# A change to a kernel

A Trainium2 kernel in raw Bass. Each change is traced through the code before it is run; then its result is given, and at the end why.

## The inputs

From the reference program:

~~~python
D_MODEL = 1024
BATCH = 1
SEQ = 256
DEPTH = 2
DEC_BATCH = 8
DEC_SEQ = 1
PAST_LEN = 256
PAGE_SIZE = 128
N_A_LAYERS = DEPTH // 2
N_B_LAYERS = DEPTH - N_A_LAYERS
N_DENSE = (DEPTH + 1) // 2
N_MOE = DEPTH // 2
GLA_HEADS = 4
GLA_KEY_DIM = D_MODEL // 2
GLA_VAL_DIM = D_MODEL
GLA_DK = GLA_KEY_DIM // GLA_HEADS
GLA_DV = GLA_VAL_DIM // GLA_HEADS
GLA_GATE_RANK = 16
GLA_GATE_NORM = 16.0
GLA_CHUNK = 64
GLA_IN_DIM = 2 * GLA_KEY_DIM + 2 * GLA_VAL_DIM + GLA_GATE_RANK
SB_HEADS = 16
SB_HEAD_DIM = D_MODEL // SB_HEADS
SB_QBLOCK = 128
SB_BIAS_INIT = -7.0
D_FF = 2816
N_EXPERTS = 8
TOP_K = 2
D_FF_EXPERT = 3584
EPS = 1e-6
kernel_name = "yoco_gla_stickbreaking_adaln_decoder_step"
~~~

The reference program's inputs, by name, type and shape:

~~~text
x_prompt: float32 [1, 256, 1024]
x_sample: float32 [8, 1, 1024]
cache_k: float32 [20, 128, 16, 64]
cache_v: float32 [20, 128, 16, 64]
state_gla: float32 [1, 8, 4, 128, 256]
page_table: int32 [8, 2]
c_prompt: float32 [1, 1024]
c_sample: float32 [8, 1024]
ada_w: float32 [2, 1024, 6144]
ada_b: float32 [2, 6144]
norm_mix: float32 [2, 1024]
norm_ffn: float32 [2, 1024]
gla_w_in: float32 [1, 1024, 3088]
gla_w_gate2: float32 [1, 16, 512]
gla_b_gate: float32 [1, 512]
gla_norm: float32 [1, 256]
gla_w_out: float32 [1, 1024, 1024]
kv_norm: float32 [1024]
kv_ada_w: float32 [1024, 2048]
kv_ada_b: float32 [2048]
kv_w: float32 [1024, 2048]
sb_w_q: float32 [1, 1024, 1024]
sb_b: float32 [1, 16]
sb_w_out: float32 [1, 1024, 1024]
ffn_w_gate_up: float32 [1, 1024, 5632]
ffn_w_down: float32 [1, 2816, 1024]
moe_w_router: float32 [1, 1024, 8]
moe_b_router: float32 [1, 8]
moe_w_gate_up: float32 [1, 8, 1024, 7168]
moe_w_down: float32 [1, 8, 3584, 1024]
final_norm: float32 [1024]
final_ada_w: float32 [1024, 2048]
final_ada_b: float32 [2048]
~~~

## The kernel

This version passes the check below. Parts that the changes do not touch are left out, as marked.

~~~python
from contextlib import ExitStack
import concourse.bass as bass
from concourse import mybir
ALU = mybir.AluOpType
ACT = mybir.ActivationFunctionType
AX = mybir.AxisListType
F32 = mybir.dt.float32
F32R = mybir.dt.float32r
U32 = mybir.dt.uint32
I32 = mybir.dt.int32
P = 128
D = 1024
KC = D // P
TP = 256
NB = 8
T = TP + NB
TT = 3
TOK = [P, P, NB]
NC9 = 1 + NB
STRIP = 32
STRIPS = P // STRIP
GH, DK, DV, C = 4, 128, 256, 64
# ... lines 23 to 25 left out
SH, SD = 16, 64
PAGES = 2
FF, FE, NE = 2816, 3584, 8
FFC, FEC = FF // P, FE // P
DOWN_ROWS = -(-FFC // KC)
# ... lines 31 to 34 left out
RING = 3
UNITS = 4
QUART = 1024
# ... lines 38 to 46 stand in the diff
IN_OF = {MIX0: IN_GLA, FFN0: IN_FFN, MIX1: IN_Q, KV: IN_KV}
SHORT, SHORT_IN = list(IN_OF), list(IN_OF.values())
LONG_NO = {MIX0: 0, FFN1: 1, FINAL: 2}
ROOT_NO = {MIX0: 0, FFN0: 1, MIX1: 2, FFN1: 3, FINAL: 4}
SHIFT = {MIX0: 0, FFN0: 24, KV: 96, MIX1: 48, FFN1: 72, FINAL: 112}
SCALE = {MIX0: 8, FFN0: 32, KV: 104, MIX1: 56, FFN1: 80, FINAL: 120}
GAIN = {MIX0: 0, FFN0: 16, KV: 32, MIX1: 8, FFN1: 24, FINAL: 40}
GATE = {MIX0: 16, FFN0: 40, MIX1: 64, FFN1: 88}
# ... lines 55 to 61 left out
ADA_BANKS = [[banks for start, banks in ADA_GROUPS if start <= i][-1][i % 2] for i in range(len(ADA_ORDER))]
# ... lines 63 to 73 left out
SLOT_AT, BEFORE = [], []
for tile in STREAM:
    SLOT_AT.append(SLOT_AT[TILE_AT[STAYS[tile]]] if tile in STAYS else (SLOT_AT[-1] + 1) % RING if SLOT_AT else 0)
    BEFORE.append(max((n for n, s in enumerate(SLOT_AT[:-1]) if s == SLOT_AT[-1]), default=None))
# ... lines 78 to 91 stand in the diff
UNIT_AT = {t: 4 * n for n, t in enumerate(SPLIT)}
# ... lines 93 to 108 left out
def build(nc, A, O, cap=CAP):
    y_prompt, y_sample, k_prompt, v_prompt, gla_prompt, k_sample, v_sample, gla_sample = O
    ctx = ExitStack()
    with ctx:
        def sb(name, shape, dt=F32):
            return ctx.enter_context(nc.sbuf_tensor(name, shape, dt))
        def sem(name):
            return ctx.enter_context(nc.semaphore(name))
# ... lines 117 to 119 left out
        stage = ExitStack()
# ... lines 121 to 123 left out
        stage = ExitStack()
        e_ring = [stage.enter_context(nc.sbuf_tensor(f"e_ring{i}", [P, TILE], F32)) for i in range(2)]
# ... lines 126 to 139 left out
        ident = sb("ident", [P, P])
        ones = sb("ones", [P, P])
        neg_after = sb("neg_after", [P, P])
        before = sb("before", [P, P])
# ... lines 144 to 152 left out
        psum = ctx.enter_context(nc.psum_tensor("psum", [P, 8 * 512], F32))
        pb = [psum[:, i * 512:(i + 1) * 512] for i in range(8)]
        stages = ctx.enter_context(ExitStack())
        def st_sb(stage, name, shape, dt=F32):
            return stage.enter_context(nc.sbuf_tensor(name, shape, dt))
        hh = st_sb(stages, "hh", [P, KC, T], F32R)
        hl = st_sb(stages, "hl", [P, KC, T], F32R)
        stage = ExitStack()
# ... lines 161 to 163 left out
        def piece(at, shape, work=work):
# ... lines 165 to 173 left out
        crow, at = piece(0, [NC9, D])
        csilu, at = piece(at, [NC9, D])
        at = 0
        la, at = piece(at, [P, GH, T])
# ... lines 178 to 182 left out
        cum, at = piece(at, [P, 32, HALF])
        qd, at = piece(at, [P, 32, HALF])
        kd, at = piece(at, [P, 32, HALF])
        qo, at = piece(at, [P, 16, HALF])
        ko, at = piece(at, [P, 16, HALF])
        qe, at = piece(at, [P, GH, TP])
        dec, at = piece(at, [P, 16])
# ... lines 190 to 192 left out
        rT, at = piece(at, [GR, T])
        ktok, at = piece(at, [P, 2, GH * DK])
        st, at = piece(at, [P, 8, C])
# ... lines 196 to 199 left out
        k_rows, at = piece(at, [P, NB, DK])
        restart, _ = piece(at, [P, TP])
        rows_kv, at = piece(at, [P, 3 * P])
        ss_o, at = piece(at, [P, 2 * GH + 1])
# ... lines 204 to 211 left out
        stage = ExitStack()
# ... lines 213 to 217 left out
        stage = ExitStack()
        kvq = st_sb(stage, "kvq", [P, 24, T])
        work3 = st_sb(stage, "work3", [P, WORK3])
        kvtok, at = piece(0, [P, TT, 2 * D], work3)
        q_row, at = piece(at, [P, D], work3)
        q_rows = [h[:].rearrange("p k t -> p (k t)")[:, i * D:(i + 1) * D] for i in range(2)] + [q_row]
        p_buf, at = piece(at, [P, 2, 2, 384], work3)
        l_buf, at = piece(at, [P, 2, 2, 384], work3)
        zs, at = piece(at, [P, PAGES, NB, STRIP], work3)
        ls, at = piece(at, [P, PAGES, NB, SH], work3)
        own_v, at = piece(at, [P, 8, SD], work3)
        qs_tok, at = piece(at, [NB, D], work3)
        own, at = piece(at, [P, 8], work3)
        sel_own, at = piece(at, [P, STRIPS], work3)
# ... lines 232 to 244 left out
        stage = ExitStack()
# ... lines 246 to 267 left out
        e_ring += [st_sb(stage, "e_ring2", [P, TILE])] + [ring[slot] for slot in OLD_SLOTS]
        gathered = ExitStack()
        x_tok = st_sb(gathered, "x_tok", [P, 2, D])
# ... lines 271 to 280 stand in the diff
        square_sum = st_sb(gathered, "square_sum", [P, 2])
        squares_s = st_sb(gathered, "squares_s", [P, NB])
        gathered.close()
        last_kept = y_g[0:KC, 0:3 * P]
        back = [ring[0][:, t * 2 * D:(t + 1) * 2 * D].rearrange("p (c d) -> p c d", c=2) for t in range(2)]
# ... lines 286 to 292 stand in the diff
        stage.close()
        def sel(b):
            return ident[0:NB, b:b + 1].to_broadcast([NB, P])
        S = {}
# ... lines 297 to 318 left out
              "tile_used", "xe_turned", "xe_act_kept", "xe_dve_kept", "gate_up_kept", "e_silu", "turned",
# ... lines 320 to 343 left out
        lands, count = [], [0] * RING
# ... lines 345 to 347 left out
        e_loaded = new_loaded + [loaded[slot] for slot in OLD_SLOTS]
        E_LAND0 = [16 * 2, 16 * TT, 1] + [count[slot] for slot in OLD_SLOTS]
# ... lines 350 to 357 left out
        def quarter(raw, kind, j, ks=4):
# ... lines 359 to 363 left out
        def unit(v, kind, n, ks=4):
# ... lines 365 to 382 left out
        def landed(eng, kind, i):
# ... lines 384 to 394 stand in the diff
        def rows(w, lo, n, c0=0, c1=D):
            return w[lo:lo + n * P, c0:c1].rearrange("(k p) c -> p k c", p=P)
        @block.sync
        def _(eng):
# ... lines 399 to 401 left out
            for n, (kind, i) in enumerate(STREAM):
                dst, landing = ring[SLOT_AT[n]], loaded[SLOT_AT[n]]
# ... lines 404 to 409 left out
                if kind in ("k_cache", "v_cache"):
                    cache = A["cache_k" if kind == "k_cache" else "cache_v"].rearrange("n s h d -> n s (h d)")
                    for j in range(4):
                        b, page = 2 * i + j // 2, j % 2
                        eng.dma_start(dst[:, j * D:(j + 1) * D], cache[pages[b, page]]).then_inc(landing, 16)
                    continue
                c = i * 512
                if kind == "ada":
# ... lines 418 to 420 left out
                    eng.dma_start(cols8(dst), rows(w, 0, KC, c, c + 512)).then_inc(landing, 16)
# ... lines 422 to 426 left out
                elif kind == "ffn_down":
                    half, r = i // DOWN_ROWS, i % DOWN_ROWS
                    k = chunks_of(kind, i)
                    eng.dma_start(cols8(dst)[:, 0:k, :], rows(A["ffn_w_down"][0], r * D, k, half * 512,
                                                              half * 512 + 512)).then_inc(landing, 16)
                else:
                    w = {"gla_in": A["gla_w_in"][0], "gla_out": A["gla_w_out"][0], "kv": A["kv_w"],
                         "sb_q": A["sb_w_q"][0], "sb_out": A["sb_w_out"][0]}[kind]
# ... lines 435 to 454 stand in the diff
                if j >= E_RING - RING:
# ... lines 456 to 470 stand in the diff
            eng.memset(ones[:], 1.0).then_inc(S["consts"], 1)
            eng.memset(ident[:], 0.0).then_inc(S["consts"], 1)
            eng.memset(neg_ones[:], -1.0).then_inc(S["consts"], 1)
            eng.wait_ge(S["consts"], 3)
            eng.affine_select(out=ident[:], in_=ident[:], compare_op=ALU.not_equal, fill=1.0, base=0,
# ... lines 476 to 512 left out
            src = A["state_gla"][0].rearrange("b h k v -> b k h v")
            dst = gla_sample[0].rearrange("b h k v -> b k h v")
# ... lines 515 to 533 left out
            for g in range(STRIPS):
                lo, at0 = g * STRIP, g % 2 * 2 + g // 2
# ... lines 536 to 568 left out
            def expert_rows(e):
                eng.indirect_dma_start(xe_rows[:], None, h_rows,
# ... lines 571 to 579 stand in the diff
            eng.wait_ge(S["most_ready"], 1)
            busiest = eng.value_load(most[0:1, 0:1], min_val=0, max_val=T)
            with eng.If(busiest <= cap):
# ... lines 583 to 585 left out
                eng.wait_ge(S["rows_placed"], 5)
                eng.wait_ge(S["xe_turned"], 2)
                expert_rows(1)
                eng.nop().then_inc(S["y_kept_free"], 1)
                for e in range(NE):
# ... lines 591 to 593 left out
                    eng.wait_ge(S["y_e_kept"], e + 1)
                    send_outputs(expert_out[e * CAP:(e + 1) * CAP, :], y_e)
                    eng.wait_ge(S["y_g_kept"], e + 1)
                    send_outputs(expert_gated[e * CAP:(e + 1) * CAP, :], y_g)
                    eng.wait_ge(S["y_e_sent"], 64 * (e + 1))
                    if e < NE - 1:
                        eng.nop().then_inc(S["y_kept_free"], 1)
                eng.wait_ge(S["tile_used"], NE * PER_E)
# ... lines 602 to 616 left out
        def _(eng):
# ... lines 618 to 702 left out
            def free_bank(n):
                if n >= 4:
                    who, value = empt[n - 4]
# ... lines 706 to 919 left out
            def later_sums(g):
# ... lines 921 to 925 left out
                for a in range(2):
                    last = eng.matmul(pb[2 * (g % 2) + a][:, 256:384], neg_ones[:], lg[:, a, P:2 * P], start=False, stop=True,
                                      skip_group_check=True)
                last.then_inc(S["rc_done"], 1)
            def values(g):
# ... lines 931 to 933 left out
                to = [pb[4][a * SD:(a + 1) * SD, 0:TP] for a in range(2)]
# ... lines 935 to 1021 left out
            for t in range(TT):
                n = TOK[t]
                to = pb[5][0:n, t * NE:(t + 1) * NE]
# ... lines 1025 to 1037 left out
            eng.wait_ge(S["rows_placed"], 1)
# ... lines 1039 to 1041 left out
            for lo, hi, value in ((1, 4, 3), (4, NE, 4)):
                eng.wait_ge(S["rows_placed"], value)
# ... lines 1044 to 1049 left out
            with eng.If(busiest <= cap):
                eng.wait_ge(S["last_gains"], 1)
                for n, row in enumerate((mod[:, GATE[FFN1]:GATE[FFN1] + KC, 0], gain[:, FINAL, :, 0],
# ... lines 1053 to 1130 stand in the diff
                    t, a = i // 2, i % 2
                    for j in range(4):
                        last = eng.transpose(pb[i][:, j * P:(j + 1) * P], x[:, 4 * a + j, t * P:(t + 1) * P], ident[:])
# ... lines 1134 to 1147 left out
            with eng.Else():
                eng.wait_ge(S["expert_rows"], 16)
                eng.wait_ge(S["down_kept"], 1)
                for t in range(TT):
                    n = TOK[t]
                    last = eng.transpose(pb[4][0:NE, t * P:t * P + n], gate_tok[0:n, t, :], ident[0:n, 0:n])
                last.then_inc(S["gateT_done"], 1)
                eng.wait_ge(S["gateT_kept"], 1)
                for e in range(NE):
# ... lines 1157 to 1194 stand in the diff
                    if i == 0:
# ... lines 1196 to 1203 left out
        def _(eng):
# ... lines 1205 to 1209 left out
            def split(m, late=False):
# ... lines 1211 to 1213 left out
                ks = chunks_of(kind, i)
# ... lines 1215 to 1468 left out
            eng.copy(lg8[:], pb[4][0:NE, 0:T]).then_inc(S["lg_kept"], 1)
            def keep_h_tok(i):
                t, a = i // 2, i % 2
                eng.wait_ge(S["h_tok_turned"], i + 1)
                eng.copy(h_tok[0:TOK[t], t, a * 512:(a + 1) * 512], pb[6 + i % 2][0:TOK[t], :]).then_inc(S["h_tok_kept"], 1)
# ... lines 1474 to 1486 left out
            eng.preload_act_table_set("silu_and_others")
# ... lines 1488 to 1520 stand in the diff
                    eng.copy(x_tok[:, i // 2, i % 2 * 512:(i % 2 + 1) * 512], pb[i]).then_inc(S["once_kept"], 1)
# ... lines 1522 to 1536 left out
                link(eng.copy(y_e[0:NB, :], psum[0:NB, 5 * 512:7 * 512]))
                eng.dma_start(y_sample.rearrange("b s d -> (b s) d"), y_e[0:NB, :]).then_inc(S["y_stored"], 16)
            with eng.Else():
                eng.wait_ge(S["gateT_done"], 1)
                eng.copy(gateT[:], pb[4][0:NE, 0:T]).then_inc(S["gateT_kept"], 1)
# ... lines 1542 to 1551 stand in the diff
                    t, a = i // 2, i % 2
                    eng.wait_ge(S["y_turned"], i + 1)
                    eng.copy(ytok[0:TOK[t], t, a * 512:(a + 1) * 512], pb[4 + i % 2][0:TOK[t], :]).then_inc(S["y_kept"], 1)
        @block.vector
        def _(eng):
# ... lines 1557 to 1561 left out
            def split(m, late=False):
# ... lines 1563 to 1565 left out
                ks = chunks_of(kind, i)
# ... lines 1567 to 1569 left out
                eng.tensor_tensor(unit(w_lo, kind, m, ks), quarter(slot(kind, i), kind, m % 4, ks),
                                  unit(w_hi, kind, m, ks), ALU.subtract).then_inc(S["lo_ready"], 1)
# ... lines 1572 to 1578 left out
            def ada_add(i):
                o = ADA_ORDER[i]
                eng.wait_ge(S["ada_turned"], i + 1)
                to, got = mod[:, 4 * o:4 * o + 4, :], pb[ADA_BANKS[i]].rearrange("p (k g c) -> p k c g", k=4, c=STRIP)
# ... lines 1583 to 1604 left out
            def gain_half(a):
                ks = slice(4 * a, 4 * a + 4)
# ... lines 1607 to 1684 left out
            def add_to_x(got, k, gate, parted, value):
                xs, ts = x[:, k, TP:T], tmp8[:, k, :]
                eng.scalar_tensor_tensor(x[:, k, 0:TP], got[:, 0:TP], mod[:, gate + k, 0:1], x[:, k, 0:TP], ALU.mult, ALU.add)
                eng.tensor_tensor(ts, got[:, TP:T], mod[:, gate + k, 1:NC9], ALU.mult).then_inc(parted, 1)
                eng.wait_ge(parted, value)
                return eng.tensor_tensor(xs, xs, ts, ALU.add)
# ... lines 1691 to 1981 left out
            eng.tensor_copy(row_from[0:CAP, 0:1], pb[4][0:CAP, 0:1]).then_inc(S["rows_placed"], 1)
# ... lines 1983 to 1992 left out
            with eng.If(busiest <= cap):
# ... lines 1994 to 2004 left out
                link(eng.tensor_scalar(slot_sum[:], slot_sum[:], ELSEWHERE, None, ALU.add))
# ... lines 2006 to 2040 stand in the diff
                    link(eng.scalar_tensor_tensor(x_tok[:, t, :], back[t][:, 0, :], w1[:, t:t + 1], x_tok[:, t, :], ALU.mult, ALU.add))
# ... lines 2042 to 2063 left out
            with eng.Else():
                steps[0] = branched
                eng.tensor_tensor(gate_tok[:], hit[:], per_expert(w1[:, 0:TT]), ALU.mult)
# ... lines 2067 to 2093 stand in the diff
         (1, NB, GH, DK, DV)]
def kernel(**inputs):
# ... lines 2096 to 2105 left out
    outs = [nc.dram_tensor(f"out_{i}", s, F32, kind="ExternalOutput").ap() for i, s in enumerate(_OUTS)]
# ... lines 2107 to 2109 left out
~~~

## The check

Each version is built for the chip and then run in the instruction-level simulator with its race detector on. The run must end, and the outputs must be finite and agree with the reference within bounds. A version can fail by a data race, a semaphore race, a deadlock, NaN or inf, wrong values, a read of memory that it has not written, or a refusal by the build. The simulator fills memory that was never written with NaN and refuses most reads of bytes that still belong to an earlier tile.

## Change 1, to the kernel above

~~~diff
--- before.py
+++ after.py
@@ -38,9 +38,8 @@
 AHEAD = UNITS - 1
 CAP = 96
 ROUNDS = 3
-FULL, REST = 256, 128
+OUT = D // (ROUNDS + 1)
 E_RING = 6
-PAIR = 2
 TILE = 4096
 MIX0, FFN0, MIX1, KV, FFN1, FINAL = range(6)
 IN_GLA, IN_GLA_OUT, IN_FFN, IN_Q, IN_KV, IN_SB_OUT = range(6)
@@ -78,14 +77,14 @@
 BASE = SLOT_AT[-1] + 1
 OLD_SLOTS = [(BASE + j) % RING for j in range(RING)]
 LAST_IN = [max(n for n, s in enumerate(SLOT_AT) if s == slot) for slot in OLD_SLOTS]
-PER_E = 21
-PER_BODY = PAIR * PER_E
-UP_TILES = 14
-GROUPS = ((0, 4, FULL), (4, 4, FULL), (8, 4, FULL), (12, 2, REST))
-GROUP_CHUNKS = (8, 8, 8, 4)
-CHUNK0 = (0, 8, 16, 24)
-TURN_AT = {4: 0, 8: 1, 12: 2, 14: 3}
-ROWS_TURN_AT = 18
+HALVES = ((0, 512), (2048, 384))
+HALF_TILES = 4
+UP_TILES = 4 * HALF_TILES
+DOWN_CHUNKS = (4, 4, 4, 4, 3, 3, 3, 3)
+PER_E = UP_TILES + len(DOWN_CHUNKS)
+CHUNKS = ((0, 8), (8, 8), (16, 12))
+TURN_AT = {9: 0, 11: 1, 17: 2}
+ROWS_TURN_AT = 21
 WORK = 13 * 1024 + 96
 WORK3 = WORK - 3 * P - SH
 SPLIT = [t for t in STREAM if t[0] not in ("k_cache", "v_cache", "ada")]
@@ -271,10 +270,12 @@
         row_bc = st_sb(gathered, "row_bc", [P, 3, D])
         xe_rows = st_sb(gathered, "xe_rows", [CAP, D])
         xe = st_sb(gathered, "xe", [P, KC, CAP])
-        picks = st_sb(gathered, "picks", [P, NE * TT, CAP], F32R)
+        routing = ExitStack()
+        picks = st_sb(routing, "picks", [P, NE * TT, CAP], F32R)
+        routing.close()
         at = st_sb(gathered, "at", [P, FEC, CAP])
-        silu_e = st_sb(gathered, "silu_e", [P, ROUNDS * FULL])
-        act_e = st_sb(gathered, "act_e", [P, ROUNDS * FULL])
+        silu_e = st_sb(gathered, "silu_e", [P, ROUNDS * 512])
+        act_e = st_sb(gathered, "act_e", [P, ROUNDS * 512])
         y_e = st_sb(gathered, "y_e", [P, D])
         y_g = st_sb(gathered, "y_g", [P, D])
         gate_s = st_sb(gathered, "gate_s", [NB, 2, NB])
@@ -286,7 +287,6 @@
         back.append(ring[1][:, 0:2 * D].rearrange("p (c d) -> p c d", c=2))
         gate_bc = st_sb(stage, "gate_bc", [P, NE, T])
         gateT = st_sb(stage, "gateT", [NE, T])
-        silu_m = st_sb(stage, "silu_m", [P, 2, T])
         gated = st_sb(stage, "gated", [P, 2, T])
         act_m = st_sb(stage, "act_m", [P, FEC, T])
         ytok = st_sb(stage, "ytok", [P, TT, D])
@@ -384,11 +384,9 @@
             n = TILE_AT[kind, i]
             eng.wait_ge(loaded[SLOT_AT[n]], lands[n])
         def expert_landed(eng, it, j):
-            n = j % E_RING
-            eng.wait_ge(e_loaded[n], it * (PER_BODY // E_RING * 16) + (E_LAND0[n] + 16 * (j // E_RING + 1)))
+            eng.wait_ge(e_loaded[j % E_RING], it * (PER_E // E_RING * 16) + (E_LAND0[j % E_RING] + 16 * (j // E_RING + 1)))
         def expert_cols(j, k, lo, n):
-            i = j % PER_E
-            width = 512 if i in (12, 13) else D
+            width = 4 * HALVES[j // (2 * HALF_TILES)][1] if j < UP_TILES else D
             return e_ring[j % E_RING][:, k * width + lo:k * width + lo + n]
         def cols8(tile, n=512):
             return tile[:, 0:KC * n].rearrange("p (k c) -> p k c", k=KC)
@@ -435,20 +433,20 @@
                     eng.dma_start(cols8(dst), rows(w, 0, KC, c, c + 512)).then_inc(landing, 16)
             up, down = A["moe_w_gate_up"][0], A["moe_w_down"][0]
             def load(j, it):
-                e, i = j // PER_E, j % PER_E
-                dst = e_ring[j % E_RING]
-                expert = it * PAIR + e
-                if i < 12:
-                    s, half = i % 4 // 2, i % 2
-                    c = s * FE + i // 4 * D
-                    src = up[expert, half * 512:(half + 1) * 512, c:c + D].rearrange("(k p) c -> p k c", p=P)
-                elif i < UP_TILES:
-                    c = (i - 12) * FE + 3 * D
-                    return cols8(dst), up[expert, :, c:c + 512].rearrange("(k p) c -> p k c", p=P)
+                expert, i = it + j // PER_E, j % PER_E
+                if i < UP_TILES:
+                    lo, width = HALVES[i // (2 * HALF_TILES)]
+                    s, k = i % (2 * HALF_TILES) // HALF_TILES, i % HALF_TILES * 2
+                    n = 2
+                    c = s * FE + lo
+                    src = up[expert, k * P:(k + n) * P, c:c + 4 * width]
                 else:
-                    lo = (i - UP_TILES) * 512
-                    src = down[expert, lo:lo + 512, :].rearrange("(k p) c -> p k c", p=P)
-                return dst[:].rearrange("p (k c) -> p k c", k=4), src
+                    n = DOWN_CHUNKS[i - UP_TILES]
+                    lo = sum(DOWN_CHUNKS[:i - UP_TILES]) * P
+                    width = OUT
+                    src = down[expert, lo:lo + n * P, :]
+                return (e_ring[j % E_RING][:, 0:n * 4 * width].rearrange("p (k c) -> p k c", k=n),
+                        src.rearrange("(k p) c -> p k c", p=P))
             eng.wait_ge(S["kv_stored"], 16 * 6)
             eng.wait_ge(S["unit_used"], NU)
             for j in range(E_RING):
@@ -456,15 +454,15 @@
                     eng.wait_ge(*read_out(*STREAM[LAST_IN[j - (E_RING - RING)]]))
                 to, src = load(j, 0)
                 eng.dma_start(to, src).then_inc(e_loaded[j], 16)
-            with eng.Fori(0, NE // PAIR - 1) as it:
-                for j in range(E_RING, PER_BODY + E_RING):
+            with eng.Fori(0, NE - 1) as it:
+                for j in range(E_RING, PER_E + E_RING):
                     to, src = load(j, it)
-                    value = eng.snap(it * PER_BODY + (j - E_RING + 1))
+                    value = eng.snap(it * PER_E + (j - E_RING + 1))
                     eng.wait_ge(S["tile_used"], value)
                     eng.dma_start(to, src).then_inc(e_loaded[j % E_RING], 16)
-            for j in range(E_RING, PER_BODY):
-                to, src = load(j, NE // PAIR - 1)
-                eng.wait_ge(S["tile_used"], (NE // PAIR - 1) * PER_BODY + (j - E_RING + 1))
+            for j in range(E_RING, PER_E):
+                to, src = load(j, NE - 1)
+                eng.wait_ge(S["tile_used"], (NE - 1) * PER_E + (j - E_RING + 1))
                 eng.dma_start(to, src).then_inc(e_loaded[j % E_RING], 16)
         @block.gpsimd
         def _(eng):
@@ -571,9 +569,9 @@
                                        bass.IndirectOffsetOnAxis(row_from[0:CAP, e:e + 1], 0)).then_inc(S["expert_rows"], 16)
             def send_outputs(to, of):
                 to = to[:, :]
-                strip = of[CAP:P, 0:ROUNDS * FULL].rearrange("p (r c) -> p r c", r=ROUNDS)
-                eng.dma_start(to[:, 0:ROUNDS * FULL], of[0:CAP, 0:ROUNDS * FULL]).then_inc(S["y_e_sent"], 16)
-                eng.dma_start(to[:, ROUNDS * FULL:D].rearrange("(r p) c -> p r c", p=STRIP), strip).then_inc(S["y_e_sent"], 16)
+                strip = of[CAP:P, 0:ROUNDS * OUT].rearrange("p (r c) -> p r c", r=ROUNDS)
+                eng.dma_start(to[:, 0:ROUNDS * OUT], of[0:CAP, 0:ROUNDS * OUT]).then_inc(S["y_e_sent"], 16)
+                eng.dma_start(to[:, ROUNDS * OUT:D].rearrange("(r p) c -> p r c", p=STRIP), strip).then_inc(S["y_e_sent"], 16)
             eng.wait_ge(S["h_rows_sent"], 16 * TT)
             eng.wait_ge(S["rows_placed"], 2)
             expert_rows(0)
@@ -1053,78 +1051,80 @@
                                          mod[:, SHIFT[FINAL]:SHIFT[FINAL] + KC, 0])):
                     last = eng.transpose(pb[2][0:KC, n * P:(n + 1) * P], row, ident[:])
                 last.then_inc(S["once_turned"], 1)
-                def turn_rows():
+                def turn_rows(bank0):
                     for a in range(2):
                         for k in range(4):
-                            last = eng.transpose(pb[a][:, k * CAP:(k + 1) * CAP], xe_rows[:, (4 * a + k) * P:(4 * a + k + 1) * P],
+                            last = eng.transpose(pb[bank0 + a][:, k * CAP:(k + 1) * CAP], xe_rows[:, (4 * a + k) * P:(4 * a + k + 1) * P],
                                                  ident[0:CAP, 0:CAP])
                         last.then_inc(S["xe_turned"], 1)
-                def turn(g):
-                    bank0, width = 3 * (g % 2), GROUPS[g][2]
-                    for c in range(GROUP_CHUNKS[g]):
-                        r, lo = c * P // width, c * P % width
-                        to = pb[bank0 + c // 4][:, c % 4 * CAP:(c % 4 + 1) * CAP]
+                def turn(part):
+                    lo, n = CHUNKS[part]
+                    bank0 = 0 if part == 2 else 6
+                    base, width = HALVES[lo // 16]
+                    for c in range(lo, lo + n):
+                        r, at0 = divmod(c * P - base, width)
+                        to = pb[bank0 + (c - lo) // 4][:, (c - lo) % 4 * CAP:((c - lo) % 4 + 1) * CAP]
                         if r < ROUNDS:
-                            last = eng.transpose(to, act_e[0:CAP, r * width + lo:r * width + lo + P], ident[0:CAP, 0:CAP])
+                            last = eng.transpose(to, act_e[0:CAP, r * width + at0:r * width + at0 + P], ident[0:CAP, 0:CAP])
                             continue
                         for s in range(ROUNDS):
-                            last = eng.transpose(to[:, s * STRIP:(s + 1) * STRIP], act_e[CAP:P, s * width + lo:s * width + lo + P],
+                            last = eng.transpose(to[:, s * STRIP:(s + 1) * STRIP], act_e[CAP:P, s * width + at0:s * width + at0 + P],
                                                  ident[CAP:P, CAP:P])
                     last.then_inc(S["turned"], 1)
                 def rounds(outs, tokens, j, k, width, first, stop, opens=(0, 1, 2)):
                     for r in range(ROUNDS):
                         start = first and r in opens
                         w, rest = expert_cols(j, k, r * width, width), expert_cols(j, k, ROUNDS * width, width)
-                        eng.matmul(outs[r][0:64, :], tokens[:, 0:64], w, start=start, stop=stop, skip_group_check=True)
-                        eng.matmul(outs[r][64:CAP, :], tokens[:, 64:CAP], w, start=start, stop=stop, skip_group_check=True)
+                        for g in range(ROUNDS):
+                            strip = slice(g * STRIP, (g + 1) * STRIP)
+                            eng.matmul(outs[r][strip, :], tokens[:, strip], w, start=start, stop=stop, skip_group_check=True)
                         last = eng.matmul(outs[r][CAP:P, :], tokens[:, r * STRIP:(r + 1) * STRIP], rest, start=start, stop=stop,
                                           skip_group_check=True)
                     return last
-                down_outs = [psum[:, (6 * 512 + r * FULL):(6 * 512 + (r + 1) * FULL)] for r in range(ROUNDS)]
+                down_outs = [psum[:, 6 * 512 + r * OUT:6 * 512 + (r + 1) * OUT] for r in range(ROUNDS)]
                 eng.wait_ge(S["expert_rows"], 16)
-                turn_rows()
+                turn_rows(6)
                 eng.wait_ge(S["once_kept"], 1)
-                with eng.Fori(0, NE // PAIR) as it:
-                    for e in range(PAIR):
-                        def of(per, n):
-                            return it * (PAIR * per) + (e * per + n)
-                        eng.wait_ge(S["xe_act_kept"], of(1, 1))
-                        eng.wait_ge(S["xe_dve_kept"], of(1, 1))
-                        for i in range(PER_E):
-                            j = e * PER_E + i
-                            if i < UP_TILES:
-                                g = min(i // 4, 3)
-                                first, n_tiles, width = GROUPS[g]
-                                if i == first and g == 1:
-                                    eng.wait_ge(S["rows_placed"], 5)
-                                if i == first and g >= 2:
-                                    eng.wait_ge(S["at_act_kept"], of(4, g - 1))
-                                    eng.wait_ge(S["at_dve_kept"], of(3, g - 1))
-                                expert_landed(eng, it, j)
-                                s = (i - first) * 2 // n_tiles
-                                outs = [pb[3 * (g % 2) + r][:, s * FULL:s * FULL + width] for r in range(ROUNDS)]
-                                ks = range(KC) if n_tiles == 2 else range((i - first) % 2 * 4, (i - first) % 2 * 4 + 4)
-                                for n, k in enumerate(ks):
-                                    last = rounds(outs, xe[:, k, :], j, n, width, k == 0, k == KC - 1)
-                            else:
-                                i0 = i - UP_TILES
-                                if i0 == 0:
-                                    eng.wait_ge(S["y_kept_free"], of(1, 1))
-                                    eng.wait_ge(S["at_act_kept"], of(4, 3))
-                                    eng.wait_ge(S["at_dve_kept"], of(3, 3))
-                                if i0 == 6:
-                                    eng.wait_ge(S["at_act_kept"], of(4, 4))
-                                expert_landed(eng, it, j)
-                                for k in range(4):
-                                    c = 4 * i0 + k
-                                    last = rounds(down_outs, at[:, c, :], j, k, FULL, c == 0, c == FEC - 1, opens=(0, 2))
-                            last.then_inc(S["tile_used"], 1)
-                            if i in TURN_AT:
-                                eng.wait_ge(S["gate_up_kept"], of(4, TURN_AT[i] + 1))
-                                turn(TURN_AT[i])
-                            if i == ROWS_TURN_AT:
-                                eng.wait_ge(S["expert_rows"], it * (PAIR * 16) + (e * 16 + 32))
-                                turn_rows()
+                for e in range(NE):
+                    eng.wait_ge(S["xe_act_kept"], e + 1)
+                    eng.wait_ge(S["xe_dve_kept"], e + 1)
+                    for j in range(PER_E):
+                        if j < UP_TILES:
+                            half, s, tile = j // (2 * HALF_TILES), j % (2 * HALF_TILES) // HALF_TILES, j % HALF_TILES
+                            if tile == 0 and s == 0 and e + half >= 1:
+                                eng.wait_ge(S["e_silu"], 2 * e + half)
+                            if tile == 0 and s == 1 and e + half >= 1:
+                                eng.wait_ge(S["gate_up_kept"], 2 * e + half)
+                            if tile == 0 and s == 1 and e + half == 0:
+                                eng.wait_ge(S["rows_placed"], 5)
+                            expert_landed(eng, e, j)
+                            width = HALVES[half][1]
+                            outs = [pb[3 * s + r][:, 0:width] for r in range(ROUNDS)]
+                            for n in range(2):
+                                k = 2 * tile + n
+                                last = rounds(outs, xe[:, k, :], j, n, width, k == 0, k == KC - 1)
+                        else:
+                            i = j - UP_TILES
+                            if i in (0, 4):
+                                eng.wait_ge(S["at_act_kept"], 3 * e + 2 + i // 4)
+                                eng.wait_ge(S["at_dve_kept"], 3 * e + 2 + i // 4)
+                            expert_landed(eng, e, j)
+                            for k in range(DOWN_CHUNKS[i]):
+                                c = sum(DOWN_CHUNKS[:i]) + k
+                                last = rounds(down_outs, at[:, c, :], j, k, OUT, c == 0, c == FEC - 1, opens=(0, 2))
+                        last.then_inc(S["tile_used"], 1)
+                        if j in TURN_AT:
+                            part = TURN_AT[j]
+                            eng.wait_ge(S["gate_up_kept"], 2 * e + 1 + part // 2)
+                            if part == 0 and e >= 1:
+                                eng.wait_ge(S["y_e_kept"], e)
+                            if part == 1:
+                                eng.wait_ge(S["at_act_kept"], 3 * e + 1)
+                                eng.wait_ge(S["at_dve_kept"], 3 * e + 1)
+                            turn(part)
+                        if j == ROWS_TURN_AT:
+                            eng.wait_ge(S["expert_rows"], 16 * (e + 2))
+                            turn_rows(3)
                 eng.wait_ge(S["xe_act_kept"], NE + 1)
                 eng.wait_ge(S["xe_dve_kept"], NE + 1)
                 for i in range(4):
@@ -1157,38 +1157,34 @@
                     if e >= 2:
                         eng.wait_ge(S["gbc_kept"], e - 1)
                     eng.matmul(pb[6 + e % 2][:, 0:T], sel(e), gateT[:], start=True, stop=True).then_inc(S["gbc_done"], 1)
-                with eng.Fori(0, NE // PAIR) as it:
-                    for e in range(PAIR):
-                        def of(per, n):
-                            return it * (PAIR * per) + (e * per + n)
-                        for n in range(FEC):
-                            g = n // 8
-                            first, n_tiles, width = GROUPS[g]
-                            if n % 8 == 0:
-                                for i in range(first, first + n_tiles):
-                                    expert_landed(eng, it, e * PER_E + i)
+                with eng.Fori(0, NE) as it:
+                    for part in range(4):
+                        half, s = part // 2, part % 2
+                        tiles = range(part * HALF_TILES, (part + 1) * HALF_TILES)
+                        for j in tiles:
+                            expert_landed(eng, it, j)
+                        lo, n_chunks = ((0, 16), (16, 12))[half]
+                        for n in range(lo, lo + n_chunks):
                             if n >= 2:
-                                eng.wait_ge(S["pair_kept"], of(FEC, n - 1))
+                                eng.wait_ge(S["pair_kept" if s else "pair_silu"], it * FEC + (n - 1))
                             else:
-                                eng.wait_ge(S["down_kept"], of(56, 1))
-                            for s in range(2):
-                                for k in range(KC):
-                                    i = first + s * n_tiles // 2 + (k // 4 if n_tiles == 4 else 0)
-                                    w = expert_cols(e * PER_E + i, k % 4 if n_tiles == 4 else k, n % 8 * P, P)
-                                    last = eng.matmul(pb[2 * (n % 2) + s][:, 0:T], w, h[:, k, :], start=k == 0, stop=k == KC - 1)
-                                last.then_inc(S["gate_half_done" if s == 0 else "pair_done"], 1)
-                        eng.wait_ge(S["pair_kept"], of(FEC, FEC))
-                        for i in range(7):
-                            j = e * PER_E + UP_TILES + i
-                            expert_landed(eng, it, j)
-                            for dc in range(8):
-                                n = 8 * i + dc
-                                if n >= 4:
-                                    eng.wait_ge(S["down_kept"], of(56, n - 2))
-                                for k in range(4):
-                                    last = eng.matmul(pb[n % 4][:, 0:T], expert_cols(j, k, dc * P, P), act_m[:, 4 * i + k, :],
-                                                      start=k == 0, stop=k == 3)
-                                last.then_inc(S["down_done"], 1)
+                                eng.wait_ge(S["down_kept"], it * 64 + 1)
+                            for k in range(KC):
+                                last = eng.matmul(pb[2 * s + n % 2][:, 0:T], expert_cols(tiles[k // 2], k % 2, (n - lo) * P, P),
+                                                  h[:, k, :], start=k == 0, stop=k == KC - 1)
+                            last.then_inc(S["pair_done" if s else "gate_half_done"], 1)
+                    eng.wait_ge(S["pair_kept"], it * FEC + FEC)
+                    for i in range(8):
+                        j, c0 = UP_TILES + i, sum(DOWN_CHUNKS[:i])
+                        expert_landed(eng, it, j)
+                        for dc in range(8):
+                            n = 8 * i + dc
+                            if n >= 4:
+                                eng.wait_ge(S["down_kept"], it * 64 + (n - 2))
+                            for k in range(DOWN_CHUNKS[i]):
+                                last = eng.matmul(pb[n % 4][:, 0:T], expert_cols(j, k, dc * P, P), act_m[:, c0 + k, :],
+                                                  start=k == 0, stop=k == DOWN_CHUNKS[i] - 1)
+                            last.then_inc(S["down_done"], 1)
                 sum_squares(FINAL)
                 for i in range(2 * TT):
                     t, a = i // 2, i % 2
@@ -1488,33 +1484,35 @@
             eng.wait_ge(S["most_ready"], 1)
             busiest = eng.value_load(most[0:1, 0:1], min_val=0, max_val=T)
             with eng.If(busiest <= cap):
-                def keep_rows(count):
+                def keep_rows(count, bank=3):
                     eng.wait_ge(S["xe_turned"], count)
-                    eng.copy(xe[:, 0:4, :], pb[0][:, 0:4 * CAP].rearrange("p (k c) -> p k c", k=4)).then_inc(S["xe_act_kept"], 1)
+                    eng.copy(xe[:, 0:4, :], pb[bank][:, 0:4 * CAP].rearrange("p (k c) -> p k c", k=4)).then_inc(S["xe_act_kept"], 1)
                 eng.wait_ge(S["once_turned"], 1)
                 eng.copy(last_kept, pb[2][0:KC, 0:3 * P]).then_inc(S["once_kept"], 1)
                 eng.wait_ge(S["once_kept"], 1)
                 eng.dma_start(last_rows.rearrange("n (k p) -> k n p", p=P),
                               last_kept.rearrange("k (n p) -> k n p", n=3)).then_inc(S["last_sent"], 16)
-                keep_rows(1)
-                with eng.Fori(0, NE // PAIR) as it:
-                    for e in range(PAIR):
-                        def of(per, n):
-                            return it * (PAIR * per) + (e * per + n)
-                        for g, (first, n_tiles, width) in enumerate(GROUPS):
-                            eng.wait_ge(S["tile_used"], of(PER_E, first + n_tiles))
-                            if g >= 1:
-                                eng.wait_ge(S["gate_up_kept"], of(4, g))
-                            gates = psum[:, 3 * (g % 2) * 512:3 * (g % 2 + 1) * 512].rearrange("p (r c) -> p r c", r=ROUNDS)
-                            eng.activation(silu_e[:, 0:ROUNDS * width].rearrange("p (r c) -> p r c", r=ROUNDS), gates[:, :, 0:width],
-                                           ACT.Silu).then_inc(S["e_silu"], 1)
-                            eng.wait_ge(S["turned"], of(4, g + 1))
-                            eng.copy(at[:, CHUNK0[g]:CHUNK0[g] + 4, :], pb[3 * (g % 2)][:, 0:4 * CAP]
-                                     .rearrange("p (k c) -> p k c", k=4)).then_inc(S["at_act_kept"], 1)
-                        keep_rows(of(2, 3))
-                        eng.wait_ge(S["tile_used"], of(PER_E, PER_E))
-                        eng.wait_ge(S["y_kept_free"], of(1, 1))
-                        eng.copy(y_e[:, 0:ROUNDS * FULL], psum[:, 6 * 512:6 * 512 + ROUNDS * FULL]).then_inc(S["y_e_kept"], 1)
+                keep_rows(1, 6)
+                def keep_turned(bank, lo):
+                    return eng.copy(at[:, lo:lo + 4, :], pb[bank][:, 0:4 * CAP].rearrange("p (k c) -> p k c", k=4))
+                with eng.Fori(0, NE) as it:
+                    for half in range(2):
+                        width = HALVES[half][1]
+                        eng.wait_ge(S["tile_used"], it * PER_E + (half * 2 + 1) * HALF_TILES)
+                        if half == 1:
+                            eng.wait_ge(S["gate_up_kept"], it * 2 + 1)
+                        eng.activation(silu_e[:, 0:ROUNDS * width].rearrange("p (r c) -> p r c", r=ROUNDS),
+                                       psum[:, 0:ROUNDS * 512].rearrange("p (r c) -> p r c", r=ROUNDS)[:, :, 0:width],
+                                       ACT.Silu).then_inc(S["e_silu"], 1)
+                        for part in ((0, 1), (2,))[half]:
+                            eng.wait_ge(S["turned"], it * 3 + (part + 1))
+                            if part == 2:
+                                keep_turned(2, 24)
+                            keep_turned((6, 6, 0)[part], CHUNKS[part][0]).then_inc(S["at_act_kept"], 1)
+                    keep_rows(it * 2 + 3)
+                    eng.wait_ge(S["tile_used"], it * PER_E + PER_E)
+                    eng.wait_ge(S["y_kept_free"], it + 1)
+                    eng.copy(y_e[:, 0:ROUNDS * OUT], psum[:, 6 * 512:6 * 512 + ROUNDS * OUT]).then_inc(S["y_e_kept"], 1)
                 eng.preload_act_table_set("sqrt_and_others")
                 for i in range(4):
                     eng.wait_ge(S["once_turned"], i + 2)
@@ -1542,10 +1540,12 @@
                 for e in range(NE):
                     eng.wait_ge(S["gbc_done"], e + 1)
                     eng.copy(gate_bc[:, e, :], pb[6 + e % 2][:, 0:T]).then_inc(S["gbc_kept"], 1)
-                with eng.Fori(0, NE // PAIR) as it:
-                    for n in range(PAIR * FEC):
-                        eng.wait_ge(S["gate_half_done"], it * (PAIR * FEC) + (n + 1))
-                        eng.activation(silu_m[:, n % 2, :], pb[2 * (n % 2)][:, 0:T], ACT.Silu).then_inc(S["pair_silu"], 1)
+                with eng.Fori(0, NE) as it:
+                    for n in range(FEC):
+                        if n == 0:
+                            eng.wait_ge(S["down_kept"], it * 64 + 1)
+                        eng.wait_ge(S["gate_half_done"], it * FEC + (n + 1))
+                        eng.activation(act_m[:, n, :], pb[n % 2][:, 0:T], ACT.Silu).then_inc(S["pair_silu"], 1)
                 eng.wait_ge(S["experts_done"], 1)
                 norm(FINAL, splits=False)
                 for i in range(6):
@@ -2006,35 +2006,34 @@
                 eng.tensor_copy(row_back[:], slot_sum[:])
                 eng.wait_ge(S["rows_found"], 2)
                 eng.tensor_copy(row_from[0:CAP, 1:NE], pb[3][0:CAP, 2:2 * NE].rearrange("p (e n) -> p e n", n=2)[:, :, 0]).then_inc(S["rows_placed"], 1)
-                def keep_rows(count):
+                def keep_rows(count, bank=4):
                     eng.wait_ge(S["xe_turned"], count)
-                    eng.tensor_copy(xe[:, 4:KC, :], pb[1][:, 0:4 * CAP].rearrange("p (k c) -> p k c", k=4)).then_inc(S["xe_dve_kept"], 1)
+                    eng.tensor_copy(xe[:, 4:KC, :], pb[bank][:, 0:4 * CAP].rearrange("p (k c) -> p k c", k=4)).then_inc(S["xe_dve_kept"], 1)
                 def gate_rows():
-                    most_cols = ROUNDS * FULL
+                    most_cols = ROUNDS * OUT
                     eng.tensor_tensor(y_g[0:CAP, 0:most_cols], y_e[0:CAP, 0:most_cols], row_bc[0:CAP, 0, 0:most_cols], ALU.mult)
                     strip = [v[CAP:P, 0:most_cols].rearrange("p (r c) -> p r c", r=ROUNDS) for v in (y_g, y_e)]
                     return eng.tensor_tensor(strip[0], strip[1], row_bc[CAP:P, 0, most_cols:D].unsqueeze(1)
-                                             .to_broadcast([STRIP, ROUNDS, FULL]), ALU.mult)
-                keep_rows(2)
+                                             .to_broadcast([STRIP, ROUNDS, OUT]), ALU.mult)
+                keep_rows(2, 7)
                 eng.wait_ge(S["last_spread"], 48)
-                with eng.Fori(0, NE // PAIR) as it:
-                    for e in range(PAIR):
-                        def of(per, n):
-                            return it * (PAIR * per) + (e * per + n)
-                        for g, (first, n_tiles, width) in enumerate(GROUPS):
-                            eng.wait_ge(S["tile_used"], of(PER_E, first + n_tiles))
-                            eng.wait_ge(S["e_silu"], of(4, g + 1))
-                            ups = psum[:, 3 * (g % 2) * 512:3 * (g % 2 + 1) * 512].rearrange("p (r c) -> p r c", r=ROUNDS)
-                            by_round = lambda v: v[:, 0:ROUNDS * width].rearrange("p (r c) -> p r c", r=ROUNDS)
-                            eng.tensor_tensor(by_round(act_e), by_round(silu_e), ups[:, :, FULL:FULL + width],
-                                              ALU.mult).then_inc(S["gate_up_kept"], 1)
-                            if GROUP_CHUNKS[g] > 4:
-                                eng.wait_ge(S["turned"], of(4, g + 1))
-                                eng.tensor_copy(at[:, CHUNK0[g] + 4:CHUNK0[g] + 8, :], pb[3 * (g % 2) + 1][:, 0:4 * CAP]
-                                                .rearrange("p (k c) -> p k c", k=4)).then_inc(S["at_dve_kept"], 1)
-                        keep_rows(of(2, 4))
-                        eng.wait_ge(S["y_e_kept"], of(1, 1))
-                        gate_rows().then_inc(S["y_g_kept"], 1)
+                with eng.Fori(0, NE) as it:
+                    for half in range(2):
+                        width = HALVES[half][1]
+                        by_round = lambda v: v[:, 0:ROUNDS * width].rearrange("p (r c) -> p r c", r=ROUNDS)
+                        eng.wait_ge(S["tile_used"], it * PER_E + (half + 1) * 2 * HALF_TILES)
+                        eng.wait_ge(S["e_silu"], it * 2 + (half + 1))
+                        eng.tensor_tensor(by_round(act_e), by_round(silu_e),
+                                          psum[:, 3 * 512:6 * 512].rearrange("p (r c) -> p r c", r=ROUNDS)[:, :, 0:width],
+                                          ALU.mult).then_inc(S["gate_up_kept"], 1)
+                        for part in ((0, 1), (2,))[half]:
+                            eng.wait_ge(S["turned"], it * 3 + (part + 1))
+                            lo = CHUNKS[part][0] + 4
+                            eng.tensor_copy(at[:, lo:lo + 4, :], pb[(7, 7, 1)[part]][:, 0:4 * CAP]
+                                            .rearrange("p (k c) -> p k c", k=4)).then_inc(S["at_dve_kept"], 1)
+                    keep_rows(it * 2 + 4)
+                    eng.wait_ge(S["y_e_kept"], it + 1)
+                    gate_rows().then_inc(S["y_g_kept"], 1)
                 for t in range(2):
                     eng.wait_ge(S[f"y_back{t}"], 32)
                     eng.wait_ge(S["once_kept"], 5)
@@ -2067,27 +2066,27 @@
                 link(eng.tensor_tensor(slot_of_hit[:, 0, :, :], hit2[:], per_expert(w2[:, 0:TT]), ALU.mult))
                 eng.tensor_tensor(gate_tok[:], gate_tok[:], slot_of_hit[:, 0, :, :], ALU.add).then_inc(S["down_kept"], 1)
                 eng.wait_ge(S["gbc_kept"], NE)
-                with eng.Fori(0, NE // PAIR) as it:
-                    for e in range(PAIR):
-                        def of(per, n):
-                            return it * (PAIR * per) + (e * per + n)
-                        for n in range(FEC):
-                            eng.wait_ge(S["pair_done"], of(FEC, n + 1))
-                            eng.tensor_tensor(gated[:, n % 2, :], pb[2 * (n % 2) + 1][:, 0:T], gate_bc[:, it * PAIR + e, :],
-                                              ALU.mult).then_inc(S["gated_ready"], 1)
-                            eng.wait_ge(S["gated_ready"], of(FEC, n + 1))
-                            eng.wait_ge(S["pair_silu"], of(FEC, n + 1))
-                            eng.tensor_tensor(act_m[:, n, :], silu_m[:, n % 2, :], gated[:, n % 2, :],
-                                              ALU.mult).then_inc(S["pair_kept"], 1)
-                            if n % 8 == 7 or n == FEC - 1:
-                                eng.nop().then_inc(S["tile_used"], GROUPS[n // 8][1])
-                        for n in range(56):
-                            eng.wait_ge(S["down_done"], of(56, n + 1))
-                            eng.wait_ge(S["down_kept"], of(56, n + 1))
-                            add_to_x(pb[n % 4], n % 8, GATE[FFN1], S["down_part"], of(56, n + 1)).then_inc(S["down_kept"], 1)
-                            if n % 8 == 7:
-                                eng.nop().then_inc(S["tile_used"], 1)
-                eng.wait_ge(S["down_kept"], NE * 56 + 1)
+                with eng.Fori(0, NE) as it:
+                    for n in range(FEC):
+                        if n in (0, 16):
+                            eng.wait_ge(S["pair_silu"], it * FEC + (16 if n == 0 else FEC))
+                            eng.nop().then_inc(S["tile_used"], HALF_TILES)
+                        eng.wait_ge(S["pair_done"], it * FEC + (n + 1))
+                        eng.tensor_tensor(gated[:, n % 2, :], pb[2 + n % 2][:, 0:T], gate_bc[:, it, :],
+                                          ALU.mult).then_inc(S["gated_ready"], 1)
+                        eng.wait_ge(S["gated_ready"], it * FEC + (n + 1))
+                        eng.wait_ge(S["pair_silu"], it * FEC + (n + 1))
+                        eng.tensor_tensor(act_m[:, n, :], act_m[:, n, :], gated[:, n % 2, :],
+                                          ALU.mult).then_inc(S["pair_kept"], 1)
+                        if n in (15, FEC - 1):
+                            eng.nop().then_inc(S["tile_used"], HALF_TILES)
+                    for n in range(64):
+                        eng.wait_ge(S["down_done"], it * 64 + (n + 1))
+                        eng.wait_ge(S["down_kept"], it * 64 + (n + 1))
+                        add_to_x(pb[n % 4], n % 8, GATE[FFN1], S["down_part"], it * 64 + (n + 1)).then_inc(S["down_kept"], 1)
+                        if n % 8 == 7:
+                            eng.nop().then_inc(S["tile_used"], 1)
+                eng.wait_ge(S["down_kept"], NE * 64 + 1)
                 eng.nop().then_inc(S["experts_done"], 1)
                 norm(FINAL)
 _OUTS = [(1, TP, D), (NB, 1, D), (1, TP, SH, SD), (1, TP, SH, SD), (1, 1, GH, DK, DV), (NB, 1, SH, SD), (NB, 1, SH, SD),
~~~

### Trace

1. Hunks in order.
- Constants: `OUT` is 256. `HALVES`, `DOWN_CHUNKS`, `CHUNKS` and `TURN_AT` replace the pair and group tables.
- SBUF: `picks` goes in a closed `routing` stack, so `at` takes its address. `silu_e` and `act_e` grow to 1536 columns, and `silu_m` goes.
- `expert_landed`, `expert_cols` and sync's `load` are redone for 24 tiles per expert.
- gpsimd: `send_outputs` only renames `FULL`.
- PE under `If`: gate in banks 0-2, up in 3-5, turned activations in 6-7 or 0-2, next rows in 3-4 and down in 6-7. The expert loop is unrolled.
- PE under `Else`: four parts with gate banks 0-1 and up banks 2-3, then 64 down groups.
- ACT and DVE follow both branches, with three `turned` parts and two halves. `Else` silu writes `act_m` directly.

2. Tile arithmetic. `UP_TILES` = 16 and `PER_E` = 24, divisible by `E_RING` = 6, so `PER_E // E_RING * 16` = 64 per slot per expert. Column ranges are 0..2047 and 2048..3583, and for s=1 the last ends at 3584+2048+1536 = 7168 = 2·FE. An up tile holds 2·2048 = 4096 or 2·1536 = 3072 columns, within `TILE`. Down chunks sum to 28 = FEC, at most 4·1024 = 4096 columns each. `expert_cols` uses the same widths as `load`. No mismatch.

3. Ring. Sync loads tile j after `tile_used` reaches `it * PER_E + (j - E_RING + 1)`. At it=0, j=6 it waits for 1; at j=29 it loads expert 1 tile 5 and waits for 24. The tail loads j=6..23 of expert 7. PE's landed wait for e=1, j=0 is 64 + E_LAND0 + 16, the fifth load of slot 0. A slot is reloaded only after its previous tile was used. It closes.

4. Does `at` overwrite `picks` while it is still read? `picks` is 24·96·4 = 9216 B and `at` 28·96·4 = 10752 B, from the same start. The first `at` write follows `turned` 1. PE issues that after `eng.wait_ge(S["rows_placed"], 5)` at e=0, j=4. DVE's fifth increment sits on the copy after `eng.wait_ge(S["rows_found"], 2)`, which follows the matmuls yielding the row numbers. The writer and readers of `picks` therefore precede it. `silu_e` starts at 10752, beyond `picks`. The two larger buffers add 6144 B and the overlap saves 9216 B, so the later `gathered` buffers end 3072 B lower.

5. First `turn_rows(6)`: are banks 6-7 still being read? `keep_h_tok` reads them on ACT. PE first waits `expert_rows` 16; gpsimd issues that gather after `h_rows_sent` 16·TT, the h-token stores to DRAM, which need the copies. The lines issuing those stores are left out, but the count covers all three token blocks. `keep_rows(1, 6)` and `keep_rows(2, 7)` read the banks, and PE at e=0 waits for both kept counts of 1. Bank 2, holding the once-turned rows, is released by `once_kept` 1 before the gate matmuls.

6. Matmul groups. `rounds` writes strips 0-31, 32-63, 64-95 and 96-127 with 32-column stationary operands, each at a legal column tile. Gate and up use one bank per round, 512 or 384 columns, so at k=0 each start touches its own quadrant. Down has r=0 and r=1 in bank 6; `opens=(0, 2)` gives start to r=0 in every quadrant and none to r=1. The Trainium skill says a start clears written bits over the bank and written quadrants, so r=1 then overwrites and accumulates correctly. Transposes left in banks 6-7 are covered by this start.

7. Expert 0 by hand. j=0..3 write gate banks 0-2; ACT waits `tile_used` 4 and makes `e_silu` 1. j=4..7 write banks 3-5; DVE waits 8 and `e_silu` 1, then makes `gate_up_kept` 1. At j=8 PE waits `e_silu` 1 before overwriting banks 0-2. After j=9, part 0 waits `gate_up_kept` 1 and turns chunks 0-7 into 6-7. ACT copies bank 6 and DVE bank 7. After j=11, part 1 waits for both kept counts of 1 and reuses the banks. j=12 waits `gate_up_kept` 1. ACT's second half waits 12 and DVE's waits 16. No party waits on something behind itself.

8. Second half of expert 0. Down at j=16 waits kept counts 2, so banks 6-7 are read out. Part 2 after j=17 waits `gate_up_kept` 2, hence silu has left banks 0-2. Chunks 16-19 go to bank 0, 20-23 to 1 and 24-27 to 2, matching ACT's `keep_turned(2, 24)`, its bank 0 copy and DVE's bank 1 copy. j=20 waits counts 3 before chunk 16. ACT's uncounted bank 2 copy precedes its counted bank 0 copy on a strictly FIFO engine. `turn_rows(3)` follows the reads of banks 3-4.

9. Turn indexing. Half 0: c=12 gives divmod(1536, 512) = (3, 0), the strip branch. Half 1: c=25 gives divmod(1152, 384) = (3, 0). Every r below 3 reads columns r·width+at0, below 1536. Correct.

10. Expert crossing, e=1. The start waits xe counts 2, so `keep_rows` has read banks 3-4 before up at j=4. `e_silu` 2 and the earlier counts of 3 free banks 0-2. Part 0 waits `y_e_kept` 1 before touching banks 6-7. Is the removed PE wait on `y_kept_free` needed? It guarded banks 6-7, which ACT copies into `y_e`; part 0's wait on `y_e_kept` now does that, and ACT still waits `y_kept_free` it+1 before it writes `y_e`. `silu_e` is rewritten only after ACT passed `turned` 3, itself behind `gate_up_kept` 2. `act_e` for half 1 is written after `tile_used` 16, behind both half-0 turns. At e=7, `expert_rows` is 144, the former count, and PE ends with xe counts 9 before reusing banks 0-3.

11. `Else`, expert 0. Part 0 needs tiles 0-3; n≥2 waits `pair_silu` n-1, freeing bank n%2. DVE first waits `pair_silu` 16, then raises `tile_used` to 4, so tiles 6-7 load and part 1 runs. Could the ring starve part 2? After n=15 DVE raises 8, which admits tiles 8-13; then it waits `pair_silu` 28, which part 2 supplies. It raises 12, admitting up to tile 17, enough for part 3. After n=27 the count is 16, and eight down steps give 24.

12. `act_m` in place: silu writes column n, and DVE waits `pair_silu` n+1 before multiplying. Down waits `pair_kept` 28. The next expert's silu waits `down_kept` 65, after every down group. Down n≥4 waits n-2, counting the initial 1, so bank n%4 is free. The final wait 8·64+1 = 513 matches.

13. Operand legality. DVE's products take one PSUM input, and GpSimd touches no PSUM. Each matmul stays within 512 columns and one bank. Both inputs of the in-place multiply start at partition 0. Dynamic index `gate_bc[:, it, :]` has the loop counter as before. Nothing new is illegal in the printed lines.

14. Forecast. No fault was found. The riskiest access is `at` over `picks`, closed by `rows_placed` 5 before the first turn; next is bank 6-7 reuse, closed by `y_e_kept` and the `at` counts. Left-out readers of banks 6-7 during routing are the remaining uncertainty. The version should pass.

Verdict before the run: it passes the check (chance of passing: 82 in 100).

### Result

The version passed the check. It also gave the right result on a Trainium2 chip.

## Why change 1 passed

A near version failed with a data race:

~~~text
PsumBankConflict: PSUM bank conflict (core 0): PE WRITE(psum) and the earlier DVE READ(psum) both use PSUM bank 3, partitions 0-31, and nothing orders them: the earlier instruction is DVE instruction #612 and engine PE is only synchronized with DVE instructions through #605.
Prior Instruction I-15963 : DVE TensorCopy wait:S[rows_found]>=2 out=[dt.uint32@row_from_set+1:[[8, 96], [1, 7]]] in=[dt.float32@psum_set+1538:[[4096, 96], [2, 7]]]  update:S[rows_placed]++1
[cut]
~~~

From that version to this one (the hunks that bear on the fault; 3 others are left out):

~~~diff
--- before.py
+++ after.py
@@ -1052,8 +1052,8 @@
                     last = eng.transpose(pb[2][0:KC, n * P:(n + 1) * P], row, ident[:])
                 last.then_inc(S["once_turned"], 1)
-                def turn_rows():
+                def turn_rows(bank0):
                     for a in range(2):
                         for k in range(4):
-                            last = eng.transpose(pb[3 + a][:, k * CAP:(k + 1) * CAP], xe_rows[:, (4 * a + k) * P:(4 * a + k + 1) * P],
+                            last = eng.transpose(pb[bank0 + a][:, k * CAP:(k + 1) * CAP], xe_rows[:, (4 * a + k) * P:(4 * a + k + 1) * P],
                                                  ident[0:CAP, 0:CAP])
                         last.then_inc(S["xe_turned"], 1)
@@ -1084,7 +1084,6 @@
                 down_outs = [psum[:, 6 * 512 + r * OUT:6 * 512 + (r + 1) * OUT] for r in range(ROUNDS)]
                 eng.wait_ge(S["expert_rows"], 16)
-                turn_rows()
+                turn_rows(6)
                 eng.wait_ge(S["once_kept"], 1)
-                eng.wait_ge(S["rows_placed"], 5)
                 for e in range(NE):
                     eng.wait_ge(S["xe_act_kept"], e + 1)
@@ -1097,4 +1096,6 @@
                             if tile == 0 and s == 1 and e + half >= 1:
                                 eng.wait_ge(S["gate_up_kept"], 2 * e + half)
+                            if tile == 0 and s == 1 and e + half == 0:
+                                eng.wait_ge(S["rows_placed"], 5)
                             expert_landed(eng, e, j)
                             width = HALVES[half][1]
@@ -1124,5 +1125,5 @@
                         if j == ROWS_TURN_AT:
                             eng.wait_ge(S["expert_rows"], 16 * (e + 2))
-                            turn_rows()
+                            turn_rows(3)
                 eng.wait_ge(S["xe_act_kept"], NE + 1)
                 eng.wait_ge(S["xe_dve_kept"], NE + 1)
@@ -1492,5 +1493,5 @@
                 eng.dma_start(last_rows.rearrange("n (k p) -> k n p", p=P),
                               last_kept.rearrange("k (n p) -> k n p", n=3)).then_inc(S["last_sent"], 16)
-                keep_rows(1)
+                keep_rows(1, 6)
                 def keep_turned(bank, lo):
                     return eng.copy(at[:, lo:lo + 4, :], pb[bank][:, 0:4 * CAP].rearrange("p (k c) -> p k c", k=4))
@@ -2008,7 +2007,7 @@
                 eng.wait_ge(S["rows_found"], 2)
                 eng.tensor_copy(row_from[0:CAP, 1:NE], pb[3][0:CAP, 2:2 * NE].rearrange("p (e n) -> p e n", n=2)[:, :, 0]).then_inc(S["rows_placed"], 1)
-                def keep_rows(count):
+                def keep_rows(count, bank=4):
                     eng.wait_ge(S["xe_turned"], count)
-                    eng.tensor_copy(xe[:, 4:KC, :], pb[4][:, 0:4 * CAP].rearrange("p (k c) -> p k c", k=4)).then_inc(S["xe_dve_kept"], 1)
+                    eng.tensor_copy(xe[:, 4:KC, :], pb[bank][:, 0:4 * CAP].rearrange("p (k c) -> p k c", k=4)).then_inc(S["xe_dve_kept"], 1)
                 def gate_rows():
                     most_cols = ROUNDS * OUT
@@ -2017,5 +2016,5 @@
                     return eng.tensor_tensor(strip[0], strip[1], row_bc[CAP:P, 0, most_cols:D].unsqueeze(1)
                                              .to_broadcast([STRIP, ROUNDS, OUT]), ALU.mult)
-                keep_rows(2)
+                keep_rows(2, 7)
                 eng.wait_ge(S["last_spread"], 48)
                 with eng.Fori(0, NE) as it:
~~~

The likeliest break is PSUM bank 3 at the first expert. DVE fills `row_from[0:CAP, 1:NE]` by reading `pb[3][0:CAP, 2:2 * NE]` and then adds the fifth `rows_placed`. PE's wait for `expert_rows` 16 does not cover that read, because gpsimd issues `expert_rows(0)` after `rows_placed` 2 only.

In the near version the first `turn_rows()` wrote `pb[3 + a]` before `eng.wait_ge(S["rows_placed"], 5)`. The message names the read: psum_set+1538 is 3·512+2, DVE #612, while PE is ordered only through #605. The PE write is likely the first transpose of `turn_rows`, since its instruction is cut.

This version calls `turn_rows(6)`, with ACT reading bank 6 and DVE bank 7. It waits for `rows_placed` 5 at e=0, j=4, just before the first matmul into banks 3-5. Later calls use `turn_rows(3)`, when that read is long past. The kernel before change 1 was safe the same way: its `turn_rows` used banks 0 and 1, and the same wait stood at group 1, before bank 3.

The deciding rule, no two engines unordered on one bank and quadrant, is in the message and in the Trainium skill's PSUM page.

The trace in hindsight. Steps 4, 5, 7 and 8 carried the forecast, but the deciding hazard was only half seen. Step 4 uses `rows_placed` 5 for `at` over `picks`; no step mentions DVE's read of `pb[3]`, the access that the same wait protects at j=4.

Step 11 is false in "which admits tiles 8-13": load j needs j−5, so count 4 already admits tiles 6-9 and count 8 adds 10-13. The conclusion stands.

Step 4 rests on left-out PE lines before `rows_found`, and step 5 on left-out h-row stores. The pass settles in the simulator the doubt of step 14 about left-out readers of banks 6-7; the chip run gave the right result too.

To carry over. When a change moves a PE write to another PSUM bank, list the pending reads of that bank by other engines and check that the wait ahead of the write covers the last of them; a semaphore from a DMA that needs only an earlier count does not.
